# A change to a kernel

A Trainium2 kernel in Tile. Each change is traced through the code before it is run; then its result is given, and at the end why.

## The inputs

From the reference program:

~~~python
D_MODEL = 1024
BATCH = 1
SEQ = 1024
DEPTH = 2
DEC_BATCH = 8
DEC_SEQ = 1
PAST_LEN = 8192
PAGE_SIZE = 128
N_MIXERS = 2
N_CONV_LAYERS = (DEPTH + 1) // 2
N_RWKV_LAYERS = DEPTH // 2
N_META = 16
CONV_WIDTH = 31
CONV_BUF = CONV_WIDTH - 1
HEAD_SIZE = 64
N_HEADS = D_MODEL // HEAD_SIZE
D_FF = 4 * D_MODEL
DECAY_LORA = 64
AAA_LORA = 64
GATE_LORA = 128
RMS_EPS = 1e-6
LN_EPS = 1e-5
GN_EPS = 64e-5
L2_EPS = 1e-12
kernel_name = "hybrid_conformer_conv_rwkv7_step"
_drawn_inputs = setup_inputs
def setup_inputs(seed: int = 0) -> dict:
    key = jax.random.key(seed)
    ks = iter(jax.random.split(key, 64))
    D = D_MODEL
    NC = N_CONV_LAYERS
    NR = N_RWKV_LAYERS
    def nrm(shape, scale):
        return jax.random.normal(next(ks), shape, jnp.float32) * scale
    def uni(shape, lo, hi):
        return jax.random.uniform(next(ks), shape, jnp.float32, lo, hi)
    return {
        "x_prompt": nrm((BATCH, SEQ, D), 1.0),
        "x_sample": nrm((DEC_BATCH, DEC_SEQ, D), 1.0),
        "state_conv": nrm((NC, DEC_BATCH, CONV_BUF, D), 0.5),
        "state_shift": nrm((NR, DEC_BATCH, D), 1.0),
        "state_wkv": nrm((NR, DEC_BATCH, N_HEADS, HEAD_SIZE, HEAD_SIZE), 0.3),
        "meta_tokens": nrm((N_META, D), 1.0),
        "norm_mix": 1.0 + nrm((DEPTH, D), 0.05),
        "norm_mlp": 1.0 + nrm((DEPTH, D), 0.05),
        "norm_final": 1.0 + nrm((D,), 0.05),
        "conv_w_pw1": nrm((NC, D, 2 * D), D ** -0.5),
        "conv_b_pw1": nrm((NC, 2 * D), 0.02),
        "conv_w_dw": nrm((NC, CONV_WIDTH, D), CONV_WIDTH ** -0.5),
        "conv_b_dw": nrm((NC, D), 0.02),
        "conv_ln_g": 1.0 + nrm((NC, D), 0.05),
        "conv_ln_b": nrm((NC, D), 0.02),
        "conv_w_pw2": nrm((NC, D, D), D ** -0.5),
        "conv_b_pw2": nrm((NC, D), 0.02),
        "rwkv_x_mix": uni((NR, 6, D), 0.0, 1.0),
        "rwkv_w_r": nrm((NR, D, D), D ** -0.5),
        "rwkv_w_k": nrm((NR, D, D), D ** -0.5),
        "rwkv_w_v": nrm((NR, D, D), D ** -0.5),
        "rwkv_w_o": nrm((NR, D, D), D ** -0.5),
        "rwkv_w0": uni((NR, D), -3.0, 1.0),
        "rwkv_w1": nrm((NR, D, DECAY_LORA), 0.5 * D ** -0.5),
        "rwkv_w2": nrm((NR, DECAY_LORA, D), 0.5 * DECAY_LORA ** -0.5),
        "rwkv_a0": nrm((NR, D), 0.1),
        "rwkv_a1": nrm((NR, D, AAA_LORA), 0.5 * D ** -0.5),
        "rwkv_a2": nrm((NR, AAA_LORA, D), 0.5 * AAA_LORA ** -0.5),
        "rwkv_g1": nrm((NR, D, GATE_LORA), D ** -0.5),
        "rwkv_g2": nrm((NR, GATE_LORA, D), GATE_LORA ** -0.5),
        "rwkv_k_k": 0.85 + nrm((NR, D), 0.05),
        "rwkv_k_a": 1.0 + nrm((NR, D), 0.05),
        "rwkv_r_k": nrm((NR, N_HEADS, HEAD_SIZE), 0.1),
        "rwkv_gn_g": 1.0 + nrm((NR, D), 0.05),
        "rwkv_gn_b": nrm((NR, D), 0.02),
        "w_mlp_in": nrm((DEPTH, D, D_FF), D ** -0.5),
        "w_mlp_out": nrm((DEPTH, D_FF, D), D_FF ** -0.5),
    }
def setup_inputs(seed=0):
    import zlib
    import numpy as np
    out = dict(_drawn_inputs(seed))
    spreads = {}
    factors = {'conv_b_pw1': 2.681, 'conv_ln_b': 3.063, 'rwkv_gn_g': 3.55, 'rwkv_gn_b': 8.0}
    for name, (base, spread) in spreads.items():
        noise = np.random.default_rng([zlib.crc32(name.encode()), seed]).standard_normal(out[name].shape)
        drawn = base * np.exp(spread * noise) if base else spread * noise
        out[name] = __import__('jax').numpy.asarray(drawn.astype(out[name].dtype))
    for name, factor in factors.items():
        out[name] = (out[name] * factor).astype(out[name].dtype)
    return out
~~~

## The kernel

This version passes the check below. Parts that the changes do not touch are left out, as marked.

~~~python
from contextlib import ExitStack
from itertools import chain
import concourse.bass as bass
import concourse.tile as tile
from concourse import mybir
from concourse.masks import make_identity
F32 = mybir.dt.float32
F32R = mybir.dt.float32r
BF16 = mybir.dt.bfloat16
AF = mybir.ActivationFunctionType
ALU = mybir.AluOpType
AX = mybir.AxisListType
PSUM = bass.MemoryType.PSUM
P = 128
D = 1024
KT = D // P
DFF = 4096
META = 16
SEQ = 1024
DEC = 8
NP_TOK = META + SEQ
T = NP_TOK + DEC
CW = 31
CB = CW - 1
HS = 64
NCH = 1 + SEQ // HS
# ... lines 27 to 30 left out
CHUNKS = [(1, 4), (5, 4), (9, 4), (13, 4)]
N2 = 352
G2 = [(16, 328), (344, 352), (696, 352)]
GN = [(lo + i, min(128, n - i)) for lo, n in G2 for i in range(0, n, 128)]
GN_OF = [[i for i, (lo, n) in enumerate(GN) if a <= lo < a + w] for a, w in G2]
# ... lines 36 to 41 left out
def hybrid_step(tc, x_prompt, x_sample, state_conv, state_shift, state_wkv, meta_tokens,
# ... lines 43 to 52 left out
    with ctx:
        def pool(stack, name, bufs, **kw):
            return stack.enter_context(tc.tile_pool(name=name, bufs=bufs, reuse_waits="tile", **kw))
        consts = pool(ctx, "consts", 1)
        ident = consts.tile([P, P], F32, name="ident")
# ... lines 58 to 60 left out
        eps_t = consts.tile([P, 4], F32, name="eps_t")
# ... lines 62 to 72 left out
        d_y = dram.tile([T, D], F32, name="d_y")
        d_z = dram.tile([P, KT, T], F32, name="d_z")
# ... lines 75 to 77 left out
        d_lr = dram.tile([2, P, KT, 2, P], F32, name="d_lr")
# ... lines 79 to 108 left out
        cur = {}
        def open_tmp(stack, nmax, tag, bufs=3, **kw):
# ... lines 111 to 113 left out
        def stat(name, tag, bufs, w=None):
            return cur["stat"].tile([P, w or cur["n"]], F32, name=name, tag=tag, bufs=bufs)
        def open_weights(stack, raw_bufs, bufs, tag):
            if raw_bufs:
                cur["raw"] = pool(stack, f"wraw{tag}", raw_bufs)
            cur["wsp"] = pool(stack, f"wsp{tag}", 1)
            cur["bufs"] = bufs
        def split(hi, lo, src, eng_lo):
            nc.scalar.copy(hi, src)
            eng_lo.tensor_sub(lo, src, hi.bitcast(F32))
        def load_raw(src, shape, name):
            a, b = shape
            raw = cur["raw"].tile([P, 8 * P], F32, name=f"{name}_raw", tag="raw")
            nc.sync.dma_start(raw[:, :a * b].rearrange("p (a b) -> p a b", a=a), src)
            return raw
        def load_w(src, shape, name, eng_lo, tag="w", raw=None):
            a, b = shape
            if raw is None:
                raw = load_raw(src, shape, name)
            nb = cur["bufs"][tag]
            hi = cur["wsp"].tile([P, 8 * P], F32R, name=f"{name}_hi", tag=tag + "h", bufs=nb)
            lo = cur["wsp"].tile([P, 8 * P], F32R, name=f"{name}_lo", tag=tag + "l", bufs=nb)
# ... lines 136 to 146 left out
        def blocks_of(raw):
            return raw.rearrange("p (a b) -> p a b", a=KT)
        def col_stream(cols, ahead):
            raws = {}
            for i in range(len(cols)):
# ... lines 152 to 154 left out
                yield blocks_of(raws.pop(i))
        def mm3(ps, w, act, first, last):
            nc.tensor.matmul(ps, w[0], act[0], start=first, stop=False)
            nc.tensor.matmul(ps, w[1], act[0], start=False, stop=False)
            nc.tensor.matmul(ps, w[0], act[1], start=False, stop=last)
        def bank(name, tag="mm"):
            return cur[tag].tile([P, 512], F32, name=name, tag=tag)
# ... lines 162 to 171 stand in the diff
        def tt(name, tag):
            return cur["tmp"].tile([P, cur["n"]], F32, name=name, tag=tag)
        def mean_parts(src, n, name, square, tag="acc"):
            accs = []
# ... lines 176 to 189 left out
        def mean_bcast(accs, n, name):
            ps = bank(f"st_{name}", "x")
            for i, acc in enumerate(accs):
                nc.tensor.matmul(ps[:, :n], ones_d, acc[:, :n], start=i == 0, stop=i == len(accs) - 1)
            return ps
        def square_sums(n, name, place, engs, own=False):
            out, first = [], []
            def add(k, src):
                sq = place(k)
                nc.scalar.activation(sq, src, AF.Square)
                i = k % len(engs)
                if k >= KT - 2:
                    out.append(sq)
                elif k < len(engs):
                    (out if own else first).append(sq)
                else:
                    a = b = out[i][:, :n] if i < len(out) else None
                    if a is None:
                        out.append(stat(f"acc_{name}{i}", f"acc{i}", 1))
                        a, b = out[i][:, :n], first[i]
                    engs[i].tensor_add(a, b, sq)
            return add, out
        def rstd_of(ps, n, eps_i, name, tag="rs", bufs=2):
            sd = stat(f"sd_{name}", "sd", 1)
            nc.scalar.activation(sd[:, :n], ps[:, :n], AF.Sqrt, bias=eps_t[:, eps_i:eps_i + 1])
            rs = stat(f"rs_{name}", tag, bufs)
# ... lines 216 to 227 stand in the diff
            it = iter(gen)
            while True:
                with tc.high_priority(offset=offset):
                    try:
                        wait = next(it)
                    except StopIteration:
                        return
                yield wait
        def filler(points, *streams):
            its = [(chain.from_iterable(gens), n) for gens, n in streams]
# ... lines 238 to 250 left out
        def mlp(layer, groups, lag, eng_w, eng_h, fill=None, done=None):
# ... lines 252 to 254 left out
            def load_in(j):
                return load_col(w_in, j, f"wi{layer}_{groups[0][0]}_{j}", eng_w)
            def load_out(b):
                for i in range(2):
                    src = w_out[2 * b * P:(2 * b + 2) * P, i * 4 * P:(i + 1) * 4 * P].rearrange("(j p) c -> p j c", p=P)
                    yield load_w(src, (2, 4 * P), f"wo{layer}_{groups[0][0]}_{b}_{i}", eng_w)
            def inp(j, w, group):
                gn, hv, n, ah, al, rs, hid_pool = group
                if j % 2 == 0:
                    hid[gn, j // 2] = [hid_pool.tile([P, 2, cur["wide"]], F32R, name=f"h{q}{layer}{gn}_{j}", tag=f"h{q}") for q in "hl"]
                hh, hl = hid[gn, j // 2]
# ... lines 266 to 272 stand in the diff
            def out(b, i, w, group):
                gn, hv, n, ah, al, rs, hid_pool = group
                hh, hl = hid[gn, b]
                for m in range(4):
                    ps = bank(f"out{layer}_{b}_{gn}_{4 * i + m}")
                    for j in range(2):
                        mm3(ps[:, :n], [part[:, j, m * P:(m + 1) * P] for part in w], (hh[:, j, :n], hl[:, j, :n]), j == 0, j == 1)
                    with tc.high_priority(offset=HA):
                        nc.vector.tensor_add(hv[:, 4 * i + m, :], hv[:, 4 * i + m, :], ps[:, :n])
# ... lines 282 to 287 left out
            last = nj - 1
# ... lines 289 to 306 left out
        with ExitStack() as l0:
# ... lines 308 to 311 left out
            actp = [pool(l0, f"actp0{i}", 1) for i in range(2)]
# ... lines 313 to 324 left out
            def segments(g):
                c0, n = G0[g]
                out = []
                for c in range(0, n, P):
# ... lines 329 to 333 left out
                    lo, hi = max(a, META), min(b, NP_TOK)
# ... lines 335 to 353 left out
            def load_vecs(tiles):
                for i in tiles:
                    st = cur["raw"].tile([P, D], F32, name=f"stg{i}", tag="raw")[:, :P]
# ... lines 357 to 364 left out
                wst = cur["raw"].tile([P, D], F32, name="wst", tag="raw")[:CW, :]
# ... lines 366 to 435 left out
                sd = [decp.tile([P, D], F32, name=f"sdec{i}", tag="st", bufs=2)[:4 * CB, :] for i in range(2)]
# ... lines 437 to 522 left out
            def post(g):
# ... lines 524 to 529 left out
                hv = h[g][:, :, :n]
                ah, al, rs = mlp_in(actp[1], hv, n, 0, f"m0{g}", sums)
# ... lines 532 to 598 left out
        lm = ctx.enter_context(ExitStack())
        masks = pool(lm, "masks", 1)
# ... lines 601 to 606 left out
        def block_ind(w, name, view):
# ... lines 608 to 613 left out
            q = masks.tile([P, v.shape[1]], F32, name=name + "q")
            nc.vector.tensor_reduce(q, v, axis=AX.X, op=ALU.add)
            return q
        par32 = block_ind(32, "par32", lambda t: t.rearrange("p (b q) -> p q b", q=2))
        nmask = masks.tile([P, 32], F32, name="nmask")
        nc.vector.tensor_scalar(nmask, m_ar[:, :32], par32[:, 0:1], None, op0=ALU.mult)
        nc.vector.scalar_tensor_tensor(nmask, m_ar[:, 32:HS], par32[:, 1:2], nmask, op0=ALU.mult, op1=ALU.add)
        hsum = masks.tile([P, P], F32, name="hsum")
# ... lines 622 to 627 stand in the diff
        lw = ctx.enter_context(ExitStack())
        wk = pool(lw, "wk", 1, side="right")
        ld = ctx.enter_context(ExitStack())
        open_tmp(ld, N1, "1", 3, side="right")
        PB = [2 * p for p in range(KT)]
        hsel = masks.tile([P, PB[-1] + P], F32, name="hsel")
# ... lines 634 to 642 left out
        half = masks.tile([P, 2 * KT], F32, name="half")
        for i, b in enumerate(("w0", "a0")):
            nc.vector.tensor_scalar(half[:, i * KT:(i + 1) * KT], pvec[:, col[b]:col[b] + KT], 0.5, None, op0=ALU.mult)
        hvec = lambda b, p: half[:, (b == "a0") * KT + p:(b == "a0") * KT + p + 1]
        wc = masks.tile([P, KT, NCH], F32, name="wc")
        ddec = masks.tile([P, KT, 6, DEC], F32, name="ddec")
        negs = masks.tile([P, 2 * KT], F32, name="negs")
        for i, b in enumerate(("k_k", "k_a")):
            nc.vector.tensor_scalar(negs[:, i * KT:(i + 1) * KT], pvec[:, col[b]:col[b] + KT], -1.0, None, op0=ALU.mult)
        nvec = lambda b, p: negs[:, (b == "k_a") * KT + p:(b == "k_a") * KT + p + 1]
# ... lines 653 to 667 stand in the diff
        def second(parts, name):
            raw = lorap.tile([P, D], F32, name=name)
            for rows, src in parts:
                nc.sync.dma_start(raw[rows], src)
            return blocks_of(raw)
# ... lines 673 to 678 stand in the diff
            nm = lambda s, *a: f"{s}{g}" + "".join(f"_{x}" for x in a)
            hx = hnp.tile([P, KT, 1 + N1], F32, name=nm("hx"), tag="hx")
            if g == 0:
                nc.gpsimd.memset(hx[:, :, 0:1], 0.0)
                nc.sync.dma_start(hx[:, :, 1:1 + n], d_hn[:, :, :n])
            else:
                nc.sync.dma_start(hx[:, :, :1 + n], d_hn[:, :, c0 - 1:c0 + n])
            yield
            xx = hnp.tile([P, KT, N1], F32, name=nm("xx"), tag="xx")
            for k in range(KT):
# ... lines 689 to 716 stand in the diff
            for g in range(4):
                for p in range(KT):
                    yield "r", g, p
                    yield "v", g, p
# ... lines 721 to 734 left out
        def keys(g, fill):
            c0, n = G1[g]
            nm = lambda s, *a: f"{s}{g}" + "".join(f"_{x}" for x in a)
            mix = prep[g][0]
            act = [mix(2, k) for k in range(KT)]
            pn = bank(nm("pn"), "x")
            add_pn = lambda: None
            def to_pn(p, sq):
                return lambda: nc.tensor.matmul(pn[:, :n], head_sel(p), sq[:, :n], start=p == 0, stop=p == KT - 1)
            for p in range(KT):
                yield
                ps = proj(next(wrkv), act, n, nm("k", p), fill)
                k_ = pr.tile([P, N1], F32, name=nm("st", p), tag="st", bufs=2)
                nc.scalar.copy(k_[:, :n], ps[:, :n])
                nc.sync.dma_start(d_k[:, p, c0:c0 + n], k_[:, :n])
                sq = pr.tile([P, N1], F32, name=nm("sq", p), tag="rk", bufs=2)
                nc.scalar.activation(sq[:, :n], ps[:, :n], AF.Square, scale=vec("k_k", p))
                add_pn()
                add_pn = to_pn(p, sq)
            r16 = lorap.tile([P, N1], F32, name=nm("r16"), tag="lf")
            r16p = norm[g] = [lorap.tile([P, N1], F32R, name=nm("r16" + q), tag="r16" + q, bufs=2)[:, :n] for q in "hl"]
            add_pn()
            nc.vector.tensor_scalar(r16[:, :n], pn[:, :n], L2_EPS * L2_EPS, None, op0=ALU.max)
            nc.scalar.activation(r16[:, :n], r16[:, :n], AF.Sqrt)
            nc.vector.reciprocal(r16[:, :n], r16[:, :n])
            split(*r16p, r16[:, :n], nc.vector)
        carry = {"tail": lambda: None}
        def mixer_in(g, tick):
            c0, n = G1[g]
            npr = min(c0 + n, NP_TOK) - c0
            a0 = META if g == 0 else 0
            ch0, ncg = CHUNKS[g]
            nm = lambda s, *a: f"{s}{g}" + "".join(f"_{x}" for x in a)
            smask = hnp.tile([P, N1], F32, name=nm("smask"), tag="smask")
            nc.gpsimd.memset(smask, 1.0)
            nc.gpsimd.memset(smask[:, 0:1], 0.0)
# ... lines 771 to 777 stand in the diff
                    cur_, nxt = nxt, load(p + 1) if p + 1 < KT else None
                    yield p, cur_
            def mixed(i):
                return [mix(i, k) for k in range(KT)]
# ... lines 782 to 796 stand in the diff
                        nc.tensor.matmul(ps[:, npr:], w[:, j + 1, :], sps[:, k], start=False, stop=k == KT - 1)
                return ps
            lg = lorap.tile([P, N1], F32, name=nm("lg"), tag="lg")
            def decay_rate(ws):
                ps = narrow(ws, "wa")
                nc.scalar.activation(lwa[0][HALF[0], :n], ps[HALF[0]], AF.Tanh)
                nc.scalar.copy(lwa[1][HALF[1], :n], ps[HALF[1]])
            def gate(ws):
                ps = narrow(ws, "g")
                nc.scalar.activation(lg[:, :n], ps, AF.Tanh, scale=0.5)
# ... lines 807 to 828 left out
            def finish(p, rk, ab, vv):
                def trace():
# ... lines 831 to 874 left out
                    bv = t_("bv", p, "bv", 2)
# ... lines 876 to 882 left out
            late, later = (lambda: lambda: None), lambda: None
            for p, rk2 in ahead_of(fetch):
# ... lines 885 to 890 left out
                gt = t_("gt", p, "gt", 2)
# ... lines 892 to 895 left out
                for i, (t, b, nb, sign) in enumerate(((cum, "w", "w0", 0.5), (nav, "a", "a0", -0.5))):
                    pl = lora2(wa2, p, lwa[i], f"{b}{p}")
# ... lines 898 to 927 left out
                ab = pr.tile([P, 5, 4, HS], F32, name=nm("ab", p), tag="ab", bufs=2)
                for s in segs:
# ... lines 930 to 933 left out
                    nc.vector.tensor_mul(out(0), two(rk2[:, 0:3:2, :]), e)
                    nc.vector.tensor_mul(out(2), two(wa[:, :2, :]), cols(em, s).unsqueeze(2).broadcast_to([P, s[2], 2, s[3]]))
                if npr < n:
                    for i, src in enumerate((ex[:, 4, 1:1 + DEC], km[:, npr:n], nkk[:, npr:n], bb[:, npr:n])):
# ... lines 938 to 943 stand in the diff
                            pass
                        ks = keys(g + 1, both)
                        next(ks)
                    for _ in keys_of(p):
                        next(ks, None)
# ... lines 949 to 957 stand in the diff
            nc.gpsimd.memset(st["sv"][HALF[q], :, q, :], 0.0)
        xas = [wk.tile([P, KT, 2, P], F32, name=f"xa{i}") for i in range(2)]
        for t in xas:
            for q in range(2):
                nc.gpsimd.memset(t[HALF[1 - q], :, q, HS:], 0.0)
        def inverses(c, n):
            B = n * 32
            blocks = lambda d: d[c:c + n].rearrange("c k (e s) t -> (c k e) s t", s=32)
            ni = wk.tile([P, 32, 32], F32, name=f"ni{c}", tag="ni")[:B]
            nc.sync.dma_start(ni, blocks(d_n))
            yield 5
            for j in range(30, 0, -1):
                wd = 31 - j
                o = wk.tile([P, 256], F32, name=f"tt{c}_{j}", tag="tt")[:B, :j * wd].rearrange("p (s t) -> p s t", t=wd)
                nc.vector.tensor_mul(o, ni[:, :j, j:j + 1].broadcast_to([B, j, wd]), ni[:, j:j + 1, j + 1:].broadcast_to([B, j, wd]))
                nc.vector.tensor_add(ni[:, :j, j + 1:], ni[:, :j, j + 1:], o)
                if j % 4 == 0:
                    yield 1.5
# ... lines 976 to 981 stand in the diff
        flat = lambda t: t.rearrange("p k t -> p (k t)")
# ... lines 983 to 992 stand in the diff
                nc.sync.dma_start(xa[HALF[q], :, q, :], d_ab[c, HALF[q], :, 0, :])
            bk = w_([P, KT, P], "bk", c)
            nc.sync.dma_start(bk[HALF[0]], d_ab[c, HALF[0], :, 1, :])
            for i in range(2):
                nc.sync.dma_start(bk[HALF[1], :, i * HS:(i + 1) * HS], d_ab[c, HALF[1], :, 1, (1 - i) * HS:(2 - i) * HS])
            nr, no = w_([P, KT, 2, HS], "nr", c, bufs=2), w_([P, KT, 32], "no", c)
            p32 = w_([P, KT, 32], "p32", c, bufs=2)
# ... lines 1000 to 1005 left out
            for j in range(0, KT, 2):
# ... lines 1007 to 1010 left out
                pv = ps.rearrange("p (i q x) -> p i q x", i=2, q=2)
                for q in range(2):
                    r_k = HALF[1 - q]
                    nc.scalar.copy(no[Q[2 * q], j:j + 2, :], pv[Q[2 * q], :, q, 32:64])
                    nc.vector.tensor_mul(xa[r_k, j:j + 2, q, :HS], pv[r_k, :, q, :HS], mk[r_k, :, :HS])
                nc.vector.tensor_mul(nr[:, j:j + 2].rearrange("p i q x -> p (i q) x"),
                                     ps.rearrange("p (i x) -> p i x", x=P)[:, :, HS:],
                                     m_ar[:, HS:].unsqueeze(1).broadcast_to([P, 4, HS]))
                if j == 2:
                    yield RW[1]
            x32 = w_([P, KT, 32], "x32", c)
            nc.vector.transpose(flat(x32), flat(p32))
# ... lines 1023 to 1035 stand in the diff
            sv, uv = st["sv"], st["uv"]
            def quads(name, pairs, lhs, rhs):
                ps = bank(f"{name}{c}", "w")
                for p in range(KT):
# ... lines 1040 to 1072 left out
            _, pv = quads("po", up, lambda i, p: gg[Q[i], p, :], lambda i, p: p32[Q[i], p, :])
# ... lines 1074 to 1121 left out
            st["done"] = c
            yield RW[8]
        CHUNK_WAIT = sum(RW)
        def recurrence():
            for c in range(NCH):
                yield from chunk(c)
        RC = 0
        RE = 0
        NG = 0
# ... lines 1131 to 1136 stand in the diff
                w = next(rec)
                if w is None:
                    break
                st["credit"] -= w
            st["credit"] = min(st["credit"], 0)
        def decode_step():
            with ExitStack() as s:
                dk = pool(s, "dk", 1)
                for q in range(4):
                    pt = bank(f"pdd{q}", "x")
                    for i in range(2):
                        nc.tensor.transpose(pt[:6 * DEC, i * P:(i + 1) * P],
                                            ddec[:, 2 * q + i].rearrange("p i b -> p (i b)"), ident)
                    dst = tt(f"dst{q}", "t2")[:6 * DEC, :256]
                    nc.scalar.copy(dst, pt[:6 * DEC, :256])
                    nc.scalar.dma_start(d_dec.rearrange("i b d -> (i b) d")[:, q * 256:(q + 1) * 256], dst)
                    yield 3
                dq = dk.tile([P, 6, HS], F32, name="dq")
                nc.scalar.dma_start(dq, d_dec.rearrange("i b (h c) -> (b h) i c", c=HS))
                yield 6
                sa = dk.tile([P, HS], F32, name="sa")
                yd = dk.tile([P, HS], F32, name="yd")
# ... lines 1159 to 1169 stand in the diff
                    nc.vector.tensor_mul(t4, S, overv(2))
                    nc.vector.tensor_reduce(sa[:, vs], t4, axis=AX.X, op=ALU.add)
                    nc.vector.tensor_mul(S, S, overv(0))
                    nc.vector.tensor_mul(t4, overk(sa[:, vs]), overv(3))
                    nc.vector.tensor_add(S, S, t4)
                    nc.vector.tensor_mul(t4, overk(dq[:, 5, vs]), overv(1))
                    nc.vector.tensor_add(S, S, t4)
                    nc.vector.tensor_mul(t4, S, overv(4))
                    nc.vector.tensor_reduce(yd[:, vs], t4, axis=AX.X, op=ALU.add)
# ... lines 1179 to 1207 stand in the diff
                z = cur["eq"].tile([P, KH * P], F32, name=f"ez{i}_{hf}", tag="eq")
                for k in range(KH):
                    p = hf * KH + k
                    nc.scalar.activation(z[:, k * n:(k + 1) * n], pt[:, k * n:(k + 1) * n], AF.Identity, scale=vec("gn_g", p), bias=vec("gn_b", p))
# ... lines 1212 to 1262 stand in the diff
                    add(m, h1[:, m, :n])
                    fill()
            def final(g):
                lo, n = G2[g]
                hv = hl[g][:, :, :n]
                accs = mean_parts(hv, n, f"f{g}", True, "facc")
                yield 3
                for k in range(KT):
                    if k % 2:
                        nc.scalar.activation(hv[:, k, :], hv[:, k, :], AF.Copy, scale=vec("norm_final", k))
# ... lines 1273 to 1289 left out
                for j, i in enumerate(starts):
# ... lines 1291 to 1293 left out
                    ot = (outp if g < 2 else cur["raw"]).tile([P, D], F32, name=f"ot{g}_{i}", tag="raw")
                    for hf in range(2):
# ... lines 1296 to 1301 left out
                        else:
                            nc.vector.tensor_scalar(ot[:w, cs], pt[:w, :], ss[:w, j:j + 1], None, op0=ALU.mult)
# ... lines 1304 to 1308 left out
            def until(last):
                while st["done"] < last:
                    with tc.high_priority(offset=RE):
                        wait = next(rec)
# ... lines 1313 to 1319 stand in the diff
                hv = hl[g][:, :, :n]
                return (g, hv, n, *mlp_in(actp, hv, n, 1, f"m1{g}", sums), hidp)
# ... lines 1322 to 1330 stand in the diff
                    pass
            lw.close()
            outp = pool(l1, "outp", 1)
            cur["wide"] = max(n for lo, n in G2[1:])
            right = dict(side="right")
            residp2, actp2, hidp2 = pool(l1, "resid2", 2, **right), pool(l1, "actp2", 1, **right), pool(l1, "hidp2", 2, **right)
            fill, rest = filler(2 * KT, ([ng2], NGB))
            add, sums = sums_of(1)
            mixer_out(1, residp2, actp, fill, add)
# ... lines 1340 to 1345 left out
            add, sums = sums_of(2)
            mixer_out(2, residp2, actp2, fill, add)
            end = []
            def done(g):
# ... lines 1350 to 1365 left out
def kernel(**inputs):
# ... lines 1367 to 1371 left out
    for name in _INS:
        a = _np.ascontiguousarray(inputs[name])
        arrays[f"in_{name}_dram"] = a
        args.append(nc.dram_tensor(f"in_{name}_dram", a.shape, mybir.dt.from_np(a.dtype), kind="ExternalInput").ap())
    for i, (shape, dtype) in enumerate(_OUTS):
        dt = mybir.dt.from_np(_np.dtype(dtype))
        args.append(nc.dram_tensor(f"out_{i}_dram", shape, dt, kind="ExternalOutput").ap())
# ... lines 1379 to 1382 left out
~~~

## The check

Each version is built for the chip and then run in the instruction-level simulator with its race detector on. The run must end, and the outputs must be finite and agree with the reference within bounds. A version can fail by a data race, a semaphore race, a deadlock, NaN or inf, wrong values, a read of memory that it has not written, or a refusal by the build. The simulator fills memory that was never written with NaN and refuses most reads of bytes that still belong to an earlier tile. Tile gives a tile its slot at its first write; tiles of one tag take their slots in the order in which the code first writes them, while other ready work may be reordered; a deadlock over slots is found when the kernel is built. The race detector takes semaphore waits and drains, with what follows from them, as order. Queue order serves between TensorE's matmuls and transposes, except in the row-tile case below; on another engine it does not order a compute instruction's write after an earlier compute instruction's read, whatever the distance. It also counts as data races, when nothing orders them, two engines on one PSUM bank and 32-partition quadrant, reads included; two matmuls from different row tiles of one tiling mode into one bank and quadrant; and two Pool instructions in which different Q7 cores both read or both write the same 16 partitions, the cores being counted from each operand's start partition. A wait on an engine's compute instruction covers its earlier compute instructions. Most reads of SBUF or PSUM bytes last written under another tensor's name are refused, padding included.

## Change 1, to the kernel above

~~~diff
--- before.py
+++ after.py
@@ -162,10 +162,14 @@
         def dense(w, act, n, name, fill=None):
             ps = bank(f"ps_{name}")
             for k in range(KT):
-                mm3(ps[:, :n], (w[0][:, k, :], w[1][:, k, :]), (act[0][:, k, :n], act[1][:, k, :n]), k == 0, k == KT - 1)
+                mm3(ps[:, :n], (w[0][:, k, :], w[1][:, k, :]), [tile_of(part, k)[:, :n] for part in act], k == 0, k == KT - 1)
                 if fill and k == KT // 2 - 1:
                     fill()
             return ps
+        def tile_of(act, k):
+            return act[k] if isinstance(act, list) else act[:, k]
+        def new_acts(pl, name, nmax):
+            return [[pl.tile([P, nmax], F32R, name=f"{name}_{q}{k}", tag=f"act{q}{k}") for k in range(KT)] for q in "hl"]
         def new_act(pl, name, nmax, tag="act"):
             return (pl.tile([P, KT, nmax], F32R, name=f"{name}_h", tag=f"{tag}h"),
                     pl.tile([P, KT, nmax], F32R, name=f"{name}_l", tag=f"{tag}l"))
@@ -216,12 +220,19 @@
             nc.vector.reciprocal(rs[:, :n], sd[:, :n])
             return rs
         def mlp_in(pl, hv, n, layer, name, sums):
-            rs = rstd_of(mean_bcast(sums, n, name), n, 0, name, "rsm", 2)
-            ah, al = new_act(pl, name, cur["wide"])
+            late = []
+            def rs():
+                if not late:
+                    late.append(rstd_of(mean_bcast(sums, n, name), n, 0, name, "rsm", 2))
+                return late[0]
+            ah, al = (new_acts if layer else new_act)(pl, name, cur["wide"])
+            if not layer:
+                rs()
             for k in range(KT):
                 g = vec("norm_mlp", layer * KT + k)
-                nc.scalar.activation(ah[:, k, :n], hv[:, k, :], AF.Copy, scale=g)
-                nc.vector.scalar_tensor_tensor(al[:, k, :n], hv[:, k, :], g, ah[:, k, :n].bitcast(F32),
+                hi, lo = tile_of(ah, k), tile_of(al, k)
+                nc.scalar.activation(hi[:, :n], hv[:, k, :], AF.Copy, scale=g)
+                nc.vector.scalar_tensor_tensor(lo[:, :n], hv[:, k, :], g, hi[:, :n].bitcast(F32),
                                                op0=ALU.mult, op1=ALU.subtract)
             return ah, al, rs
         def ranked(offset, gen):
@@ -266,7 +277,7 @@
                 ps = dense(w, (ah, al), n, f"in{layer}_{j}_{gn}", fill)
                 with tc.high_priority(offset=HR):
                     r = tt(f"r{layer}_{j}_{gn}", "t1")
-                    nc.vector.scalar_tensor_tensor(r[:, :n], ps[:, :n], 0.0, rs[:, :n], op0=ALU.max, op1=ALU.mult)
+                    nc.vector.scalar_tensor_tensor(r[:, :n], ps[:, :n], 0.0, rs()[:, :n], op0=ALU.max, op1=ALU.mult)
                     s = tt(f"s{layer}_{j}_{gn}", "t2")
                     nc.scalar.activation(s[:, :n], r[:, :n], AF.Square)
                     split(hh[:, j % 2, :n], hl[:, j % 2, :n], s[:, :n], eng_h)
@@ -622,6 +633,7 @@
         nc.vector.memset(hsum, 0.0)
         for sl in HALF:
             nc.vector.memset(hsum[sl, sl], 1.0)
+        cur["raw"] = pool(lm, "wrawd", 5)
         cur["mm"] = pool(lm, "psum1", 4, space=PSUM)
         cur["x"] = pool(lm, "psx1", 1, space=PSUM)
         cur["w"] = pool(lm, "psw", 3, space=PSUM)
@@ -653,15 +665,14 @@
         omka = masks.tile([P, KT], F32, name="omka")
         nc.vector.tensor_scalar(omka, pvec[:, col["k_a"]:col["k_a"] + KT], -1.0, 1.0, op0=ALU.mult, op1=ALU.add)
         hnp = pool(ld, "hnp", 1)
-        cur["raw"] = pool(ld, "wrawd", 5)
-        wide = pool(ld, "wided", 2)
-        mixp = pool(ld, "mixp", 25)
+        wide = pool(ld, "wided", 4)
+        mixp = pool(ld, "mixp", 24)
         lorap = pool(ld, "lorap", 1)
         pr = pool(ld, "pr", 1)
-        def open_ep(stack, bufs, tag):
+        def open_ep(stack, tag, **bufs):
             for name in ("ey", "ebv", "egt", "eq"):
-                cur[name] = pool(stack, name + tag, bufs if name == "ey" else 1)
-        open_ep(ld, 1, "d")
+                cur[name] = pool(stack, name + tag, bufs.get(name, 1))
+        open_ep(ld, "d", ey=2)
         lwa = [lorap.tile([P, N1], F32, name=f"l{b}") for b in "wa"]
         for i, t in enumerate(lwa):
             nc.scalar.copy(t[HALF[1 - i]], hsel[HALF[1 - i], 0:1].broadcast_to([HS, N1]))
@@ -673,6 +684,23 @@
         wg2 = second([(slice(0, P), rwkv_g2[0])], "wg2")
         wa2 = second([(HALF[0], rwkv_w2[0]), (HALF[1], rwkv_a2[0])], "wa2")
         prep, norm = {}, {}
+        sst = cur["raw"].tile([P, D], F32, name="sst", tag="raw")
+        nc.scalar.dma_start(sst[:DEC, :], state_shift[0])
+        sps = masks.tile([P, KT, DEC], F32, name="sps")
+        def shift_in():
+            pv = bank("pss", "x")
+            for k in range(KT):
+                nc.tensor.transpose(pv[:, k * DEC:(k + 1) * DEC], sst[:DEC, k * P:(k + 1) * P], ident[:DEC, :DEC])
+            nc.scalar.copy(sps.rearrange("p k b -> p (k b)"), pv[:, :KT * DEC])
+        def shift_out(hx, npr):
+            so = cur["raw"].tile([P, D], F32, name="so", tag="raw")
+            for half in range(2):
+                pv = bank(f"pso{half}")
+                for q in range(4):
+                    nc.tensor.transpose(pv[:DEC + 1, q * P:(q + 1) * P], hx[:, half * 4 + q, npr:npr + DEC + 1], ident)
+                nc.scalar.copy(so[:DEC + 1, half * 512:(half + 1) * 512], pv[:DEC + 1, :])
+            nc.scalar.dma_start(o_shift_prompt[0], so[0:1, :])
+            nc.scalar.dma_start(o_shift_sample[0], so[1:DEC + 1, :])
         def prepare(g):
             c0, n = G1[g]
             npr = min(c0 + n, NP_TOK) - c0
@@ -689,28 +717,13 @@
                 (nc.gpsimd if k % 3 == 2 else nc.vector).tensor_sub(xx[:, k, :npr], hx[:, k, 0:npr], hx[:, k, 1:1 + npr])
                 yield
             if npr < n:
-                sst = cur["raw"].tile([P, D], F32, name="sst", tag="raw")
-                nc.scalar.dma_start(sst[:DEC, :], state_shift[0])
-                pv = bank("pv", "x")
-                for k in range(KT):
-                    nc.tensor.transpose(pv[:, k * DEC:(k + 1) * DEC], sst[:DEC, k * P:(k + 1) * P], ident[:DEC, :DEC])
-                sps = hnp.tile([P, KT, DEC], F32, name=nm("sps"), tag="sps")
-                nc.scalar.copy(sps.rearrange("p k b -> p (k b)"), pv[:, :KT * DEC])
                 nc.vector.tensor_sub(xx[:, :, npr:n], sps, hx[:, :, 1 + npr:1 + n])
-                so = cur["raw"].tile([P, D], F32, name="so", tag="raw")
-                for half in range(2):
-                    pv = bank(f"pso{half}", "x")
-                    for q in range(4):
-                        nc.tensor.transpose(pv[:DEC + 1, q * P:(q + 1) * P], hx[:, half * 4 + q, npr:npr + DEC + 1], ident)
-                    nc.scalar.copy(so[:DEC + 1, half * 512:(half + 1) * 512], pv[:DEC + 1, :])
-                nc.scalar.dma_start(o_shift_prompt[0], so[0:1, :])
-                nc.scalar.dma_start(o_shift_sample[0], so[1:DEC + 1, :])
             def mix(i, k):
                 t = mixp.tile([P, N1], F32, name=nm("mx", i, k), tag="mx")
                 nc.vector.scalar_tensor_tensor(t[:, :n], xx[:, k, :n], vec("x_mix", i * KT + k), hx[:, k, 1:1 + n],
                                                op0=ALU.mult, op1=ALU.add)
                 return t[:, :n]
-            prep[g] = mix, hx, sps if npr < n else None
+            prep[g] = mix, hx
         def blocks_used():
             for p in range(KT):
                 yield "k", 0, p
@@ -771,7 +784,7 @@
             nc.gpsimd.memset(smask[:, a0:a0 + ncg * HS].rearrange("p (c t) -> p c t", t=HS)[:, :, 0:1], 0.0)
             if npr < n:
                 nc.gpsimd.memset(smask[:, npr:n], 0.0)
-            mix, hx, sps = prep.pop(g)
+            mix, hx = prep.pop(g)
             def ahead_of(load):
                 nxt = load(0)
                 for p in range(KT):
@@ -782,15 +795,16 @@
             HK = KT // 2
             def narrow_w(i, name):
                 out = []
-                for hf in range(2):
-                    raw = wide.tile([P, D], F32, name=nm(name, hf) + "_raw", tag="wide")
-                    nc.sync.dma_start(blocks_of(raw), d_lr[i, :, hf * HK:(hf + 1) * HK].rearrange("p k s c -> p (k s) c"))
-                    out.append(blocks_of(raw))
+                for q in range(HK):
+                    raw = wide.tile([P, 4 * P], F32, name=nm(name, q) + "_raw", tag="wide")
+                    v = raw.rearrange("p (a b) -> p a b", a=4)
+                    nc.sync.dma_start(v, d_lr[i, :, 2 * q:2 * q + 2].rearrange("p k s c -> p (k s) c"))
+                    out.append(v)
                 return out
             def narrow(ws, name):
                 ps = bank(nm("p", name))[:, :n]
                 for k in range(KT):
-                    w, j = ws[k // HK], k % HK * 2
+                    w, j = ws[k // 2], k % 2 * 2
                     nc.tensor.matmul(ps, w[:, j, :], hx[:, k, 1:1 + n], start=k == 0, stop=False)
                     nc.tensor.matmul(ps[:, :npr], w[:, j + 1, :], hx[:, k, :npr], start=False, stop=k == KT - 1 and npr == n)
                     if npr < n:
@@ -938,6 +952,8 @@
                         dd(p, i, src)
                     dd(p, 5, vv[:, npr:n])
                 late = finish(p, rk, ab, vv)
+                if g == 3 and p == 2:
+                    shift_out(hx, npr)
                 if g < 3:
                     if p == 0:
                         for _ in ranked(PP, prepare(g + 1)):
@@ -949,9 +965,10 @@
             def tail():
                 later()
                 late()()
-                st["ready"] = CHUNKS[g][0] + 3
+                for c, k in ([(0, 1)] if g == 0 else []) + [(ch0, ncg)]:
+                    invs.append(inverses(c, k))
             carry["tail"] = tail
-        st = {"done": -1, "ready": -1, "credit": 0.0}
+        st = {"done": -1, "inv": -1, "credit": 0.0, "decoded": False}
         for name, shape in (("sv", [P, KT, 2, HS]), ("uv", [P, KT, 2, HS])):
             st[name] = wk.tile(shape, F32, name=name)
         for q in range(2):
@@ -976,6 +993,7 @@
             nc.gpsimd.memset(ni.rearrange("p s t -> p (s t)")[:, 0:1024:33], 1.0)
             nc.sync.dma_start(blocks(d_p), ni)
             yield 1
+            st["inv"] = c + n - 1
         RW = [4.0, 2.4, 3.12, 5.0, 5.0, 1.28, 3.12, 0.8, 3.0]
         w_ = lambda shape, name, c, tag=None, bufs=1: wk.tile(shape, F32, name=f"{name}{c}", tag=tag or name, bufs=bufs)
         kv = lambda t: t.rearrange("p (k v) -> p k v", k=KT)
@@ -983,10 +1001,6 @@
         Q = [slice(32 * i, 32 * i + 32) for i in range(4)]
         chunks = {}
         def front(c):
-            if c == 0:
-                yield from inverses(0, 1)
-            if c % 4 == 1:
-                yield from inverses(c, 4)
             xa = xas[c % 2]
             for q in range(2):
                 nc.gpsimd.memset(xa[HALF[1 - q], :, q, :HS], 0.0)
@@ -1023,13 +1037,13 @@
             chunks[c] = xa, bk, nr, no, p32, x32, vt
             yield RW[2]
         def step(c):
-            if c < NCH and c <= st["ready"]:
+            if c < NCH and c <= st["inv"]:
                 if c not in fronts:
                     fronts[c] = front(c)
                 next(fronts[c], None)
         fronts = {}
         def chunk(c):
-            while c > st["ready"]:
+            while c > st["inv"]:
                 yield None
             yield from fronts.setdefault(c, front(c))
             xa, bk, nr, no, p32, x32, vt = chunks.pop(c)
@@ -1131,6 +1145,13 @@
         FN = 0
         PP = 0
         rec = ranked(RC, recurrence())
+        invs = []
+        def invert():
+            while invs:
+                wait = next(invs[0], None)
+                if wait is not None:
+                    return wait
+                invs.pop(0)
         def advance(wait, last):
             st["credit"] += wait
             while st["credit"] > 0 and st["done"] < last:
@@ -1159,11 +1180,11 @@
                 HV = HS // 16
                 s_in = state_wkv[0].rearrange("b h v k -> (b h) v k")
                 s_out = o_wkv_sample[0].rearrange("b h v k -> (b h) v k")
-                rows = lambda t: t[:, :HV * HS].rearrange("p (v k) -> p v k", k=HS)
+                rows = lambda t: t.rearrange("p (v k) -> p v k", k=HS)
                 for hv in range(HS // HV):
                     vs = slice(hv * HV, (hv + 1) * HV)
-                    S = rows(cur["ey"].tile([P, 4 * P], F32, name=f"Sdec{hv}", tag="ey"))
-                    t4 = rows(cur["eq"].tile([P, 4 * P], F32, name=f"t4{hv}", tag="eq"))
+                    S = rows(dk.tile([P, HV * HS], F32, name=f"Sdec{hv}", tag="S", bufs=2))
+                    t4 = rows(dk.tile([P, HV * HS], F32, name=f"t4{hv}", tag="t4"))
                     nc.sync.dma_start(S, s_in[:, vs, :])
                     overv = lambda i: dq[:, i:i + 1, :].broadcast_to([P, HV, HS])
                     overk = lambda t: t.unsqueeze(2).broadcast_to([P, HV, HS])
@@ -1179,29 +1200,20 @@
                     nc.sync.dma_start(s_out[:, vs, :], S)
                     yield 4
                 nc.scalar.dma_start(d_y[NP_TOK:].rearrange("b (h c) -> (b h) c", c=HS), yd)
-        def norm_gate(i):
-            lo, n = GN[i]
+                st["decoded"] = True
+        def norm_gate(units):
             KH, NH = KT // 2, KT
-            for hf in range(2):
-                ps_ = slice(hf * KH, (hf + 1) * KH)
-                y, bv, gt, sq = (cur[tag].tile([P, KH * P], F32, name=f"{tag}{i}_{hf}", tag=tag) for tag in ("ey", "ebv", "egt", "eq"))
-                nc.sync.dma_start(y[:n], d_y[lo:lo + n, hf * KH * P:(hf + 1) * KH * P])
-                yield 3
-                heads = lambda t: t[:n].rearrange("t (h v) -> t h v", v=HS)
-                ms = cur["eq"].tile([P, 2, NH], F32, name=f"ems{i}_{hf}", tag="ems")
-                over = lambda j: ms[:n, j].unsqueeze(2).broadcast_to([n, NH, HS])
-                nc.vector.tensor_reduce(ms[:n, 0], heads(y), axis=AX.X, op=ALU.add)
-                nc.vector.scalar_tensor_tensor(heads(y), over(0), -1.0 / HS, heads(y), op0=ALU.mult, op1=ALU.add)
-                nc.scalar.activation(sq[:n], y[:n], AF.Square)
-                yield 2
-                fm = lambda t: t[:, :KH * n].rearrange("p (k t) -> p k t", k=KH)
+            heads = lambda t, n: t[:n].rearrange("t (h v) -> t h v", v=HS)
+            fm = lambda t, n: t[:, :KH * n].rearrange("p (k t) -> p k t", k=KH)
+            behind = None
+            def load_rest(i, hf, y):
+                lo, n = GN[i]
+                bv, gt = (cur[tag].tile([P, KH * P], F32, name=f"{tag}{i}_{hf}", tag=tag) for tag in ("ebv", "egt"))
                 for t, src in ((bv, d_bv), (gt, d_g)):
-                    nc.sync.dma_start(fm(t), src[:, ps_, lo:lo + n])
-                nc.vector.tensor_reduce(ms[:n, 1], heads(sq), axis=AX.X, op=ALU.add)
-                nc.scalar.activation(ms[:n, 1], ms[:n, 1], AF.Sqrt, scale=1.0 / HS, bias=eps_t[:n, 2:3])
-                nc.vector.reciprocal(ms[:n, 1], ms[:n, 1])
-                nc.vector.tensor_mul(heads(y), heads(y), over(1))
-                yield 2.5
+                    nc.sync.dma_start(fm(t, n), src[:, hf * KH:(hf + 1) * KH, lo:lo + n])
+                return i, hf, y, bv, gt
+            def second_half(i, hf, y, bv, gt):
+                lo, n = GN[i]
                 pt = bank(f"yn{i}_{hf}", "w")
                 for k in range(KH):
                     nc.tensor.transpose(pt[:, k * n:(k + 1) * n], y[:n, k * P:(k + 1) * P], ident[:n, :n])
@@ -1212,51 +1224,79 @@
                 w = KH * n
                 nc.vector.tensor_add(z[:, :w], z[:, :w], bv[:, :w])
                 nc.vector.tensor_mul(z[:, :w], z[:, :w], gt[:, :w])
-                nc.sync.dma_start(d_z[:, ps_, lo:lo + n], fm(z))
-                yield 2.5
+                nc.sync.dma_start(d_z[:, hf * KH:(hf + 1) * KH, lo:lo + n], fm(z, n))
+            for i, hf in ((i, hf) for i in units for hf in range(2)):
+                while st["done"] < NEED[i] or (sum(GN[i]) > NP_TOK and not st["decoded"]):
+                    yield 1
+                lo, n = GN[i]
+                y = cur["ey"].tile([P, KH * P], F32, name=f"ey{i}_{hf}", tag="ey")
+                nc.sync.dma_start(y[:n], d_y[lo:lo + n, hf * KH * P:(hf + 1) * KH * P])
+                if behind:
+                    behind = load_rest(*behind)
+                yield 3
+                ms = cur["eq"].tile([P, 2, NH], F32, name=f"ems{i}_{hf}", tag="ems")
+                sq = cur["eq"].tile([P, KH * P], F32, name=f"eq{i}_{hf}", tag="eq")
+                over = lambda j: ms[:n, j].unsqueeze(2).broadcast_to([n, NH, HS])
+                nc.vector.tensor_reduce(ms[:n, 0], heads(y, n), axis=AX.X, op=ALU.add)
+                nc.vector.scalar_tensor_tensor(heads(y, n), over(0), -1.0 / HS, heads(y, n), op0=ALU.mult, op1=ALU.add)
+                nc.scalar.activation(sq[:n], y[:n], AF.Square)
+                yield 2
+                nc.vector.tensor_reduce(ms[:n, 1], heads(sq, n), axis=AX.X, op=ALU.add)
+                nc.scalar.activation(ms[:n, 1], ms[:n, 1], AF.Sqrt, scale=1.0 / HS, bias=eps_t[:n, 2:3])
+                nc.vector.reciprocal(ms[:n, 1], ms[:n, 1])
+                nc.vector.tensor_mul(heads(y, n), heads(y, n), over(1))
+                yield 2
+                if behind:
+                    second_half(*behind)
+                    yield 2.5
+                behind = i, hf, y
+            behind = load_rest(*behind)
+            yield 4
+            second_half(*behind)
+            yield 2.5
         NEED = [min(-(-(lo + n - META) // HS), NCH - 1) for lo, n in GN]
-        def after(last, gen):
-            while st["done"] < last:
-                yield 1
-            yield from gen
         def norm_gates(gs):
-            return ranked(NG, chain.from_iterable(after(NEED[g], norm_gate(g)) for g in gs))
+            return ranked(NG, norm_gate(gs))
         ng0 = norm_gates(GN_OF[0])
         PACE = [0, 2.0, 2.0, 2.0]
         def tick(g, slow):
+            invert()
             advance(PACE[g] * slow, NCH - 1)
             next(ng0, None)
-        with tc.manual_schedule(engines={nc.tensor.engine}):
+        in_order = lambda: tc.manual_schedule(engines={nc.tensor.engine})
+        with in_order():
+            shift_in()
+            for _ in prepare(0):
+                pass
+            for _ in keys(0, lambda: None):
+                pass
             for g in range(4):
-                if g == 0:
-                    for _ in prepare(0):
-                        pass
-                    for _ in keys(0, lambda: None):
-                        pass
                 mixer_in(g, lambda slow=1.0: tick(g, slow))
             carry["tail"]()
+            while invert():
+                pass
             advance(CHUNK_WAIT * NCH, NEED[GN_OF[0][-1]])
             for _ in ng0:
                 pass
         ld.close()
         with ExitStack() as l1:
-            open_weights(l1, 5, {"w": 5}, "f")
             open_tmp(l1, N2, "2", 3)
+            actp = pool(l1, "actp1", 1)
+            open_weights(l1, 0, {"w": 5}, "f")
             residp = pool(l1, "resid1", 1)
-            actp = pool(l1, "actp1", 1)
             hidp = pool(l1, "hidp1", 2)
-            open_ep(l1, 2, "f")
+            open_ep(l1, "f", ey=2)
             hl = {}
-            NGA, NGB, FA, FB = 262.15, 45.48, 1.57, 40
+            NGA, NGB, FA, FB = 180, 45.48, 1.5, 40
             def mixer_out(g, residp, actp, fill, add):
                 lo, n = G2[g]
                 h1 = hl[g] = residp.tile([P, KT, cur["wide"]], F32, name=f"h1_{g}", tag="h")
                 nc.sync.dma_start(h1[:, :, :n], d_h[:, :, lo:lo + n])
-                z = new_act(actp, f"z{g}", cur["wide"])
+                z = new_acts(actp, f"z{g}", cur["wide"])
                 for p in range(KT):
                     t = tt(f"zr{g}{p}", "t1")
                     nc.sync.dma_start(t[:, :n], d_z[:, p, lo:lo + n])
-                    split(z[0][:, p, :n], z[1][:, p, :n], t[:, :n], nc.vector)
+                    split(z[0][p][:, :n], z[1][p][:, :n], t[:, :n], nc.vector)
                 for m in range(KT):
                     ps = dense(load_col(rwkv_w_o[0], m, f"wo{g}_{m}", nc.gpsimd), z, n, f"oo{g}_{m}", fill)
                     nc.vector.tensor_add(h1[:, m, :n], h1[:, m, :n], ps[:, :n])
@@ -1313,7 +1353,7 @@
                     yield wait
             def sums_of(g):
                 n = G2[g][1]
-                return square_sums(n, f"m1{g}", lambda k: cur["tmp"].tile([P, cur["n"]], F32, name=f"sq{g}_{k}", tag="sq", bufs=3)[:, :n],
+                return square_sums(n, f"m1{g}", lambda k: cur["tmp"].tile([P, cur["n"]], F32, name=f"sq{g}_{k}", tag="t2")[:, :n],
                                    (nc.gpsimd, nc.vector))
             def group(g, actp, hidp, sums):
                 n = G2[g][1]
@@ -1322,9 +1362,9 @@
             ng2 = norm_gates(GN_OF[2])
             fill, rest = filler(2 * KT + MLP_POINTS,
                                 ([until(NCH - 1)], FA * CHUNK_WAIT * (NCH - 1 - st["done"])),
-                                ([decode_step(), norm_gates(GN_OF[1]), ng2], NGA))
+                                ([decode_step()], 82), ([norm_gates(GN_OF[1]), ng2], NGA))
             add, sums = sums_of(0)
-            with tc.manual_schedule(engines={nc.tensor.engine}):
+            with in_order():
                 mixer_out(0, residp, actp, fill, add)
                 mlp(1, [group(0, actp, hidp, sums)], 2, nc.gpsimd, nc.vector, fill)
                 for _ in rest:
~~~

### Trace

1. The hunks, in order.
- `dense` indexes through `tile_of`; `new_acts` makes 16 tiles, tags `acth0`..`actl7`.
- `mlp_in`: `rs` becomes a function; layer 1 postpones `mean_bcast` (bank "x").
- `inp` calls `rs()`.
- `wrawd` (5 slots) moves from `ld` to `lm`.
- `wided` 2→4, `mixp` 25→24, `ey` 1→2 in "d".
- `sst`, `sps`, `shift_in`, `shift_out` leave `prepare`; `sps` lives in `masks`, `pso` uses bank "mm".
- `narrow_w` and `narrow` use quarter blocks.
- `shift_out` runs at g=3, p=2.
- Inverses become a queue `invs`, gated by `st["inv"]`.
- `decode_step` uses `dk` tags `S` and `t4`, and sets `decoded`.
- `norm_gate` is skewed by one unit.
- The `l1` pools are reordered and raw is reused.
- Squares move from tag "sq" to "t2"; the filler has three streams.

2. `tile_of`/`new_acts`. `new_acts` returns two lists, so `act[k]` is [P, nmax]; `new_act` returns a tuple of tiles, so `act[:, k]` is used. For k=0, 3 and 7, `hi[:, :n]` and `lo[:, :n]` are written whole before `dense` reads columns `:n`. z and the MLP activations share tags with one slot each: a_k's first write waits until the matmuls reading z_k release it. All z readers precede the MLP matmuls on TensorE, so no cycle appears.

3. Delayed `rs`. In layer 0 `rs()` runs at once, as before. In layer 1 `late` holds the single result, and the sums passed as an argument remain bound. Does `out` alter `hv` first? The sums are separate square tiles and stats, and their reads of `h1` are recorded before `out` writes it, so the values stand.

4. Tag "t2", three slots. In `square_sums`, sq0 and sq1 are held, sq2 takes the third, and `tensor_add(a, b, sq)` then frees sq0 and sq2; sq3 frees sq1. At the end sq6 and sq7 stay held until `mean_bcast`, leaving one slot. Can `dst{q}` from `decode_step`, traced by `fill` before `mean_bcast`, block that? `dst` takes the free slot, is copied from `pdd` and sent out by DMA, then releases; nothing in that chain needs `mean_bcast`. The later `mean_bcast` takes bank "x" after `pdd` is read. `s` comes after `rs()`. No cycle.

5. Second part: groups 1 and 2. The call of `group(1, ...)` is in left-out lines; the case to test is that sq6 and sq7 of group 1, plus its `acc0`/`acc1` (one slot each), stay held while `mixer_out(2)` makes its squares. sq0 of group 2 takes the third slot; sq1 waits for `mean_bcast(1)`. The matmuls of `mixer_out(2)` need only z, weights and mm banks, which are released by `nc.vector.tensor_add(h1...)`, not by squares. So TensorE can reach the group 1 MLP and `rs()` even in printed order, freeing sq6, sq7 and the accs. Group 2's squares then proceed, needed only by `rs()` of group 2. `s` of group 1 follows sq7 of group 2 in tag order; sq7 depends on nothing from `s`. The suspicion closes: `rsm` has two slots for two rs tiles, and `sd` is used in turn.

6. `shift_in`/`shift_out`. `sst[:DEC]` is filled by DMA, transposed with an 8-row identity, and copied to all 64 columns of `sps`. This is traced before `prepare(0)`, so `prepare(3)` and `narrow` read written bytes. In `shift_out`, `hx[:, ., npr:npr+DEC+1]` ends at n+1, inside the loaded `1 + n`. `so[:9]` is written in both 512-column halves before two DMAs read rows 0 and 1..8. Could `so` starve in raw, if prefetched blocks hold all five slots? The next projections on TensorE consume those blocks; two mm banks remain besides `pso0` and `pso1`, and a freed slot serves `so`.

7. `narrow`. q=0 holds k=0,1 as rows 0..3; k=1 gives `ws[0]`, j=2; k=5 gives `ws[2]`, j=2; k=7 gives `ws[3]`, j=2. Shape [P,2,2,128] matches 4×128. Four slots hold one set, as two larger ones did.

8. `mixp`. Eight r mixes and eight v mixes of g plus eight k mixes of g+1 make 24, exactly the pool; the lora path reads `hx` directly through `narrow`. In `keys(0)` only eight live. The printed users fit.

9. Inverses. `tail` appends (0,1) and (1,4) for g=0, later (5,4), (9,4), (13,4), after `late()()` records the writers. `st["inv"] = c + n - 1` is set after the `d_p` DMA is recorded, and both `step` and `chunk` test it, so `front` cannot read `d_p` earlier in the trace. `while invert(): pass` sees only nonzero yields (5, 1.5, 1) until empty, hence chunk 16 becomes available before `until`.

10. `norm_gate`. Unit 0: y0 only. Unit 1: y1 takes the second `ey` slot, `load_rest` makes the five-tuple, sq1 in `eq` is reduced, then z0 reuses `eq`; `behind` becomes a triple again. The last unit is flushed after the loop. `ebv` and `egt` free at each `second_half`. GN ends with (952, 96), sum 1048 > 1040, so only it waits for `decoded`, set after the `d_y[NP_TOK:]` DMA. NEED for the first group is at most 6, reached by the `advance` before `for _ in ng0`. How `rest` drains its streams is left out; printed order puts `until` and decode first.

11. `decode_step`. HV=4, so S and t4 are [P, 256], filled whole; with two S slots the DMA out and the next DMA in are tracked per tile. The `dk` pool closes when the stream ends, before `outp` opens.

12. Space and legality. In `ld`: one more `ey` (2 KiB), one `mixp` fewer; `wided` is equal. In `l1`: three "sq" tiles fewer, 3 KiB more for `dk`. Growth is about 1 KiB and the total cannot be formed. PSUM pools are unchanged. New PSUM reads are on ScalarE, and TensorE writes them, which the Trainium skill allows; no GpSimd operand is in PSUM.

13. Weighing. No certain fault emerged. The riskiest new dependence is the held squares in "t2" across `mixer_out(2)`; it closes because dense results are evacuated by `nc.vector.tensor_add(h1[:, m, :n], ...)`, independent of squares. Remaining doubt lies in slot cycles in unseen lines and in the `ld` space. The forecast is a pass.

Verdict before the run: it passes the check (chance of passing: 72 in 100).

### Result

The version passed the check. It also gave the right result on a Trainium2 chip.

## Why change 1 passed

A near version produced NaN or inf:

~~~text
NonfiniteError: d_y_79 has 4096 nan elements, 8.333333333333332%
~~~

From that version to this one:

~~~diff
--- before.py
+++ after.py
@@ -969,5 +969,5 @@
                     invs.append(inverses(c, k))
             carry["tail"] = tail
-        st = {"done": -1, "inv": -1, "credit": 0.0}
+        st = {"done": -1, "inv": -1, "credit": 0.0, "decoded": False}
         for name, shape in (("sv", [P, KT, 2, HS]), ("uv", [P, KT, 2, HS])):
             st[name] = wk.tile(shape, F32, name=name)
@@ -1201,4 +1201,5 @@
                     yield 4
                 nc.scalar.dma_start(d_y[NP_TOK:].rearrange("b (h c) -> (b h) c", c=HS), yd)
+                st["decoded"] = True
         def norm_gate(units):
             KH, NH = KT // 2, KT
@@ -1226,5 +1227,5 @@
                 nc.sync.dma_start(d_z[:, hf * KH:(hf + 1) * KH, lo:lo + n], fm(z, n))
             for i, hf in ((i, hf) for i in units for hf in range(2)):
-                while st["done"] < NEED[i]:
+                while st["done"] < NEED[i] or (sum(GN[i]) > NP_TOK and not st["decoded"]):
                     yield 1
                 lo, n = GN[i]
~~~

The weakest place is the last gate unit. `GN` ends with (952, 96), so its `y` load reads `d_y[952:1048]`. Rows 1040 to 1047 are written only by the DMA of `yd` at the end of `decode_step`.

In the earlier kernel one chained stream, `[decode_step(), norm_gates(GN_OF[1]), ng2]`, traced that write before any of these gates. The change puts decode in its own stream, paced by 82 beside 180, so the order of one chain no longer covers the decode rows, and `st["done"] < NEED[i]` never did. `st["done"]` holds the index of the last chunk of the recurrence.

The near version had only that test. Its message fits exactly: 4096 NaN at 8.333% means 49152 elements read, which is 96 rows by 512 columns. The NaN part is 8 rows by 512 columns, the decode rows of one half. The load had been traced before the write, so the code gave Tile no earlier write to wait for.

Here `sum(GN[i]) > NP_TOK and not st["decoded"]` holds back only the unit ending at 1048, and `st["decoded"] = True` follows the DMA's trace line. The load is therefore traced after the write, and Tile's dependency tracking orders the two. The deciding rule comes from the code and the message: for Tile's dependency tracking to order a load, every writer of the rows read must be traced before it.

The trace in hindsight. The forecast was right. Step 10 decided it: it found that only (952, 96), ending at 1048, waits for `decoded`, and that the flag is set after the `d_y[NP_TOK:]` DMA. It did not say that splitting the streams had created the risk, and step 13 named the held squares in "t2" as the riskiest dependence instead. Step 5 (the call of `group(1, ...)`), step 10 (how `rest` drains) and step 11 (when `dk` closes) lean on left-out lines. The pass settles the doubts over slot cycles and the space in `ld`; the chip run gave the right result too.

To carry over. When a chained stream is split into separately paced ones, list each writer of every DRAM row a later reader loads and check that the reader's own wait, or the order of the trace, covers each of them, not only the counter it already tests.
